# A change to a kernel

A Trainium2 kernel in Tile. Each change is traced through the code before it is run; then its result is given, and at the end why.

## The inputs

From the reference program:

~~~python
D_MODEL = 1024
BATCH = 1
SEQ = 1024
DEPTH = 1
DEC_BATCH = 8
DEC_SEQ = 4
PAST_LEN = 8192
PAGE_SIZE = 128
M_HEADS = 4
M_DK = D_MODEL // 8
M_DV = D_MODEL // 8
M_WIDTH = M_HEADS * M_DV
M_CHUNK = 128
A_HEADS = 8
A_KV_HEADS = 2
A_GROUP = A_HEADS // A_KV_HEADS
A_HEAD_DIM = 64
A_WIDTH = A_HEADS * A_HEAD_DIM
A_KV_WIDTH = A_KV_HEADS * A_HEAD_DIM
WINDOW = 128
ROT_DIM = A_HEAD_DIM // 4
ROPE_THETA = 500000.0
NORM_EPS = 1e-6
IN_SIZES = (M_HEADS * M_DK, M_HEADS * M_DK, M_WIDTH, M_HEADS, M_HEADS, M_WIDTH, M_WIDTH,
            A_WIDTH, A_KV_WIDTH, A_KV_WIDTH, A_WIDTH, D_MODEL, D_MODEL)
IN_COLS = sum(IN_SIZES)
kernel_name = 'hybrid_mlstm_swa_sink_step'
_drawn_inputs = setup_inputs
def setup_inputs(seed: int = 0) -> dict:
    key = jax.random.key(seed)
    ks = jax.random.split(key, 24)
    f32 = jnp.float32
    cw = min(WINDOW, PAST_LEN)
    nrm = lambda k, shape, s: jax.random.normal(k, shape, f32) * s
    b_f = jnp.linspace(3.0, 6.0, M_HEADS, dtype=f32)[None, :] + nrm(ks[17], (DEPTH, M_HEADS), 0.1)
    return {
        'x_prompt': nrm(ks[0], (BATCH, SEQ, D_MODEL), 1.0),
        'x_sample': nrm(ks[1], (DEC_BATCH, DEC_SEQ, D_MODEL), 1.0),
        'state_C': nrm(ks[2], (DEPTH, DEC_BATCH, M_HEADS, M_DK, M_DV), 1.0),
        'state_n': nrm(ks[3], (DEPTH, DEC_BATCH, M_HEADS, M_DK), 1.0),
        'state_m': jax.random.uniform(ks[4], (DEPTH, DEC_BATCH, M_HEADS), f32, 0.0, 2.0),
        'cache_k': nrm(ks[5], (DEPTH, DEC_BATCH, cw, A_KV_HEADS, A_HEAD_DIM), 1.0),
        'cache_v': nrm(ks[6], (DEPTH, DEC_BATCH, cw, A_KV_HEADS, A_HEAD_DIM), 1.0),
        'c_prompt': nrm(ks[7], (BATCH, D_MODEL), 1.0),
        'c_sample': nrm(ks[8], (DEC_BATCH, D_MODEL), 1.0),
        'w_ada': nrm(ks[9], (DEPTH, D_MODEL, 3 * D_MODEL), 0.5 * D_MODEL ** -0.5),
        'b_ada': nrm(ks[10], (DEPTH, 3 * D_MODEL), 0.02),
        'g_norm': 1.0 + nrm(ks[11], (DEPTH, D_MODEL), 0.02),
        'w_in': nrm(ks[12], (DEPTH, D_MODEL, IN_COLS), D_MODEL ** -0.5),
        'b_igate': nrm(ks[13], (DEPTH, M_HEADS), 0.1) - 1.0,
        'b_fgate': b_f,
        'g_mnorm': 1.0 + nrm(ks[14], (DEPTH, M_WIDTH), 0.02),
        'sinks': nrm(ks[15], (DEPTH, A_HEADS), 1.0),
        'w_m_out': nrm(ks[16], (DEPTH, M_WIDTH, D_MODEL), M_WIDTH ** -0.5),
        'w_a_out': nrm(ks[18], (DEPTH, A_WIDTH, D_MODEL), A_WIDTH ** -0.5),
        'w_out': nrm(ks[19], (DEPTH, D_MODEL, D_MODEL), D_MODEL ** -0.5),
        'g_final': 1.0 + nrm(ks[20], (D_MODEL,), 0.02),
    }
def setup_inputs(seed=0):
    import zlib
    import numpy as np
    out = dict(_drawn_inputs(seed))
    spreads = {}
    factors = {}
    for name, (base, spread) in spreads.items():
        noise = np.random.default_rng([zlib.crc32(name.encode()), seed]).standard_normal(out[name].shape)
        drawn = base * np.exp(spread * noise) if base else spread * noise
        out[name] = __import__('jax').numpy.asarray(drawn.astype(out[name].dtype))
    for name, factor in factors.items():
        out[name] = (out[name] * factor).astype(out[name].dtype)
    return out
~~~

## The kernel

This version passes the check below. Parts that the changes do not touch are left out, as marked.

~~~python
from contextlib import ExitStack
import numpy as np
import concourse.bacc as bacc
import concourse.bass as bass
import concourse.tile as tile
from concourse import mybir
from concourse.bass_utils import run_bass_kernel_spmd
F32 = mybir.dt.float32
F32R = mybir.dt.float32r
I32 = mybir.dt.int32
BF16 = mybir.dt.bfloat16
AF = mybir.ActivationFunctionType
ALU = mybir.AluOpType
AX = mybir.AxisListType
PSUM = bass.MemoryType.PSUM
DRAM = bass.MemoryType.DRAM
D = 1024
SEQ = 1024
NB = 8
NT = 4
NS = NB * NT
T = SEQ + NS
NH = 4
PAST = 8192
WIN = 128
EPS = 1e-6
NEG = -1e30
KT = D // 128
PIECES = ((0, 384), (384, 384), (768, 288))
GROUPS = ((0, 1, 2), (3, 4, 5), (6, 7))
C_ID, C_S9, C_TRI, C_CM, C_AM, C_TS, C_CS, C_RS, C_S32, C_BM = 0, 128, 137, 265, 393, 649, 681, 713, 745, 777
C_END = 785
def shape_constants():
# ... lines 34 to 41 left out
    s = np.arange(NS)
    ok = (s[:, None] // NT == s[None] // NT) & (s[:, None] <= s[None])
    c[:NS, C_TS:C_TS + NS] = ok
    c[:NS, C_CS:C_CS + NS] = np.where(ok, 0, NEG)
    c[:NH, C_RS:C_RS + NS] = np.where(s % NT == 0, NEG, 0)[None]
    for r in range(9):
        c[r::32, C_S9 + r] = 1
    for r in range(NS):
        c[r::32, C_S32 + r] = 1
    c[:NS, C_BM:C_BM + NB] = s[:, None] // NT == np.arange(NB)[None]
    inv = (f(500000.0) ** (-np.arange(0, 16, 2, dtype=f) / f(16))).astype(f)
    pos = np.concatenate([np.arange(SEQ), PAST + s % NT]).astype(f)
    ang = (pos[None, :] * inv[:, None]).astype(f)
    cs, sn = np.cos(ang).astype(f), np.sin(ang).astype(f)
# ... lines 56 to 62 left out
    r = np.arange(128)
    t = r % NT
    sm = np.full((128, 2, WIN + NS), NEG, f)
    for u in range(2):
        b = u * 4 + r // 32
        sm[:, u, :WIN] = np.where(np.arange(WIN)[None] > t[:, None], 0, NEG)
        sm[:, u, WIN:] = np.where((s[None] // NT == b[:, None]) & (s[None] % NT <= t[:, None]), 0, NEG)
    return c, rope, sm
def job_columns():
    o = np.cumsum([0, 512, 512, 512, 4, 4, 512, 512, 512, 128, 128, 512, 1024])
    mq, mk, mv, mi, mf, mo, mz, aq, ak, av, az, gm, ga = (int(v) for v in o)
    i = np.arange(128)
    pair = lambda g: (i // 64 * 4 + g) * 64 + i % 64
    cols = {("ak", 0): ak + i, ("av", 0): av + i}
    for g in range(4):
# ... lines 78 to 82 left out
    for d in range(KT):
        cols["ga", d] = ga + d * 128 + i
        cols["gm", d] = gm + d * 128 + i
    return cols, np.arange(mi, mi + 8), np.concatenate([pair(g) for g in range(4)])
JOBS = {n: i for i, n in enumerate(job_columns()[0])}
class Side:
    def __init__(self, limits):
        self.now = 0.0
        self.streams = {n: {"max": m, "gap": g, "wait": [], "live": [], "next": 0.0} for n, (m, g) in limits.items()}
    def add(self, stream, gen):
        self.streams[stream]["wait"].append(gen)
    def step(self, st, item):
        try:
            item[1] = self.now + next(item[0])
        except StopIteration:
            st["live"].remove(item)
    def tick(self):
        for st in self.streams.values():
            if st["wait"] and len(st["live"]) < st["max"] and self.now >= st["next"]:
                st["live"].append([st["wait"].pop(0), self.now])
                st["next"] = self.now + st["gap"]
            for item in list(st["live"]):
                if self.now >= item[1]:
                    self.step(st, item)
                    break
    def finish(self, *names):
        for n in names:
            st = self.streams[n]
            while st["wait"] or st["live"]:
                if not st["live"]:
                    st["live"].append([st["wait"].pop(0), self.now])
                item = st["live"][0]
                self.now = max(self.now, item[1])
                self.step(st, item)
def body(tc, a):
    nc = tc.nc
    with ExitStack() as ctx:
        cp = ctx.enter_context(tc.tile_pool(name="cp", bufs=1))
        sp = ctx.enter_context(tc.tile_pool(name="sp", bufs=1))
        ps = ctx.enter_context(tc.tile_pool(name="ps", bufs=1, space=PSUM))
        dp = ctx.enter_context(tc.tile_pool(name="dp", bufs=1, space=DRAM))
        def pg(shape, name):
            return ps.tile(shape, F32, tag="g", bufs=2, name=name)
        def pa(shape, name):
            return ps.tile(shape, F32, tag="a", bufs=2, name=name)
        def pb(shape, name):
            return ps.tile(shape, F32, tag="b", bufs=2, name=name)
        def po(shape, name):
            return ps.tile(shape, F32, tag="o", bufs=2, name=name)
        def zt(shape, name, dt=F32):
            return sp.tile(shape, dt, tag="z", bufs=20, name=name)
        def ht(shape, name, dt=F32):
            return sp.tile(shape, dt, tag="half", bufs=7, name=name)
        def sm(shape, name, bufs=3, dt=F32):
            return sp.tile(shape, dt, tag=name, bufs=bufs, name=name)
        V, S, G = nc.vector, nc.scalar, nc.gpsimd
        dma = nc.sync.dma_start
        side = Side({"m": (1, 0.0), "a": (2, 6.0), "x": (1, 0.0)})
        last_pe = [None]
        def in_order(ins):
            i = getattr(ins, "ins", ins)
            if last_pe[0] is not None:
                tc.add_manual_dep(i, last_pe[0].name, mybir.DependencyInfo(
                    mybir.DependencyClass.NoSync, mybir.DependencyReason.DATA), reason="order of the products")
            last_pe[0] = i
        def mm(out, lhsT, rhs, start, stop):
            n = int(np.prod(rhs.shape[1:]))
            side.now += max(n, 250) / 2400 if rhs.dtype == F32R else max(n * 4, 128) / 2400
            in_order(nc.tensor.matmul(out, lhsT, rhs, start=start, stop=stop))
        def tr(out, in_, idn):
            side.now += 0.11
            in_order(nc.tensor.transpose(out, in_, idn))
        def recip_sqrt(v, shape, name):
            yi = sm(shape, name + "_y", 2)
            w = sm(shape, name + "_w", 2)
            V.tensor_scalar(yi.bitcast(I32), v.bitcast(I32), 1, None, op0=ALU.logical_shift_right)
            V.tensor_scalar(yi.bitcast(I32), yi.bitcast(I32), -1, 0x5F3759DF, op0=ALU.mult, op1=ALU.add)
            V.tensor_scalar(v, v, -0.5, None, op0=ALU.mult)
            for _ in range(3):
                V.tensor_tensor(w, yi, yi, op=ALU.mult)
                V.tensor_tensor(w, w, v, op=ALU.mult)
                V.scalar_tensor_tensor(yi, w, 1.5, yi, op0=ALU.add, op1=ALU.mult)
            return yi
        cst = cp.tile([128, C_END], F32, name="cst")
        dma(cst[:, :C_TRI], a["cst"][:, :C_TRI])
        ident = cst[:, C_ID:C_ID + 128]
        tri = cst[:, C_TRI:C_TRI + 128]
        cmask = cst[:, C_CM:C_CM + 128]
        amask = cst[:, C_AM:C_AM + 256]
        ones = tri[:1]
        cT = ht([128, KT, 9], "cT")
        dma(cT, a["cT"])
        vec = cp.tile([128, 36], F32, name="vec")
        dma(vec, a["vec"])
        gmn, bada, gnorm = vec[:, 0:4], vec[:, 4:28], vec[:, 28:36]
        def load_x(p):
            kn = 2 if p < 2 else 3
            ts = []
            for k in range(0, KT, kn):
                m = min(kn, KT - k)
                t = zt([128, m, PIECES[p][1]], f"x{p}_{k}")
                dma(t, a[f"xT{p}"][:, k:k + m])
                ts += [t[:, i] for i in range(m)]
            return ts
        xT = [load_x(p) for p in range(3)]
        ct = ht([128, KT, 9], "ct")
        S.activation(ct, cT, AF.Tanh, scale=0.5)
        V.scalar_tensor_tensor(ct, ct, 1.0, cT, op0=ALU.add, op1=ALU.mult)
        c32 = cp.tile([128, KT, 32], F32, name="c32")
        V.memset(c32, 0.0)
        V.tensor_scalar(c32[:, :, 0:9], ct, 0.5, None, op0=ALU.mult)
        def ada_load(chunk, name):
            raws = []
            for kk in range(KT // 2):
                raw = zt([128, 2, 512], f"adar_{name}{kk}")
                dma(raw, a["w_ada"][chunk, :, 2 * kk:2 * kk + 2])
                raws.append(raw)
            return raws
        def ada_chunk(raws, name, done):
            acc = pb([128, 512], f"ada_{name}")
            for k in range(KT):
                j = 32 * (k % 4)
                mm(acc[j:j + 32], c32[:, k], raws[k // 2][:, k % 2], start=(k < 4), stop=(k >= 4))
                yield 1.0
            mS = ht([128, 512], f"adas_{name}")
            S.copy(mS, acc)
            yield 2.5
            tp = pb([128, 4, 9], f"adat_{name}")
            for j in range(4):
                mm(tp[:, j], mS[:, j * 128:(j + 1) * 128], cst[:, C_S9:C_S9 + 9], start=True, stop=True)
            done(tp)
        A = cp.tile([128, KT, 9], F32, name="A")
        B = cp.tile([128, KT, 9], F32, name="B")
        gateT = cp.tile([128, KT, 9], F32, name="gateT")
        b1 = cp.tile([128, KT], F32, name="b1")
        V.tensor_scalar(b1, bada[:, 8:16], 1.0, None, op0=ALU.add)
        V.tensor_scalar(gmn, gmn, 0.5, None, op0=ALU.mult)
        def bc9(v, j):
            return v[:, 4 * j:4 * j + 4].unsqueeze(2).to_broadcast((128, 4, 9))
        def scale_done(j):
            def f(tp):
                o = A[:, 4 * j:4 * j + 4]
                V.tensor_tensor(o, tp, bc9(b1, j), op=ALU.add)
                V.tensor_tensor(o, o, bc9(gnorm, j), op=ALU.mult)
            return f
        def shift_done(j):
            return lambda tp: V.tensor_tensor(B[:, 4 * j:4 * j + 4], tp, bc9(bada[:, 0:8], j), op=ALU.add)
        def gate_done(j):
            return lambda tp: V.tensor_tensor(gateT[:, 4 * j:4 * j + 4], tp, bc9(bada[:, 16:24], j), op=ALU.add)
        hh = sp.tile([128, KT, T], F32R, tag="hh", bufs=1, name="hh")
        hl = sp.tile([128, KT, T], F32R, tag="hl", bufs=1, name="hl")
        one = cp.tile([128, 128], F32, name="one")
        V.memset(one, 1.0)
        def x_sq(p):
            c0, n = PIECES[p]
            acc = po([128, 384], f"xs{p}")
            for k in range(KT):
                sq = ht([128, 384], "xsq")
                S.activation(sq[:, :n], xT[p][k], AF.Square)
                j = 32 * (k % 4)
                mm(acc[j:j + 32, :n], one[:, 0:32], sq[:, :n], start=(k < 4), stop=(k >= 4))
            sums = ht([128, 384], "xsum")
            S.copy(sums[:, :n], acc[:, :n])
            return sums
        def x_rs(ps_, sums):
            blocks = [(p, i, min(128, PIECES[p][1] - i * 128)) for p in ps_ for i in range(3)]
            nb = len(blocks)
            cols = pg([128, nb], f"xc{ps_[0]}")
            for j, (p, i, m) in enumerate(blocks):
                mm(cols[:m, j:j + 1], sums[p][:, i * 128:i * 128 + m], cst[:, C_S9:C_S9 + 1], start=True, stop=True)
            ssq = cp.tile([128, nb], F32, name=f"ssq{nb}")
            if m < 128:
                V.memset(ssq[:, nb - 1:nb], 1.0)
                V.tensor_scalar(ssq[:m, nb - 1:nb], cols[:m, nb - 1:nb], 1.0 / D, EPS, op0=ALU.mult, op1=ALU.add)
            full = nb - (m < 128)
            V.tensor_scalar(ssq[:, :full], cols[:, :full], 1.0 / D, EPS, op0=ALU.mult, op1=ALU.add)
            rs = recip_sqrt(ssq, [128, nb], f"xr{nb}")
            dgs = {p: ht([128, 384], f"xdg{p}") for p in ps_}
            for j, (p, i, m) in enumerate(blocks):
                V.tensor_scalar(dgs[p][:m, i * 128:i * 128 + m], ident[:m, :m], rs[:m, j:j + 1], None, op0=ALU.mult)
            return dgs
        def x_rows(p, dg):
            rows = (pa, pa, pg)[p]([128, 384], f"xb{p}")
            for i in range(3):
                m = min(128, PIECES[p][1] - i * 128)
                c = slice(i * 128, i * 128 + m)
                mm(rows[:, c], one[:m], dg[:m, c], start=True, stop=True)
            return rows
        def x_mul(p, rows, ks):
            for k in ks:
                V.tensor_tensor(xT[p][k], xT[p][k], rows[:, :PIECES[p][1]], op=ALU.mult)
        def h_part(k, p):
            c0, n = PIECES[p]
            m = n if p < 2 else 256
            x = xT[p][k]
            S.activation(x[:, :m], x[:, :m], AF.Identity, bias=B[:, k, 0:1], scale=A[:, k, 0:1])
            if p == 2:
                xv = x[:, 256:288].rearrange("p (b t) -> p b t", t=NT)
                bb = lambda m: m[:, k, 1:9].unsqueeze(2).to_broadcast((128, NB, NT))
                V.tensor_tensor(xv, xv, bb(A), op=ALU.mult)
                V.tensor_tensor(xv, xv, bb(B), op=ALU.add)
            V.tensor_copy(hh[:, k, c0:c0 + n], x)
            V.tensor_tensor(hl[:, k, c0:c0 + n], x, hh[:, k, c0:c0 + n].bitcast(F32), op=ALU.subtract)
        def weights(src, kn, name):
            raw = sp.tile([128, kn, 128], F32, tag="wr", bufs=2, name="wr_" + name)
            dma(raw, src)
            return raw, kn, name
        def split_weights(raw, kn, name, eng):
            lo = sp.tile([128, kn, 128], F32R, tag="wl", bufs=2, name="wl_" + name)
            hi = sp.tile([128, kn, 128], F32R, tag="wh", bufs=2, name="wh_" + name)
            S.copy(hi, raw)
            eng.tensor_tensor(lo, raw, hi.bitcast(F32), op=ALU.subtract)
            return hi, lo
        banks = [pg]
        def piece(w, rh, rl, kn, name, p, evac):
            wh, wl = w
            c0, n = PIECES[p]
            banks.append(banks.pop(0))
            acc = banks[-1]([128, 384], f"g_{name}{p}")
            o = acc[:, :n]
            for k in range(kn):
# ... lines 304 to 306 left out
                if k < kn - 1:
                    side.tick()
            evac(p, acc, c0, n)
            side.tick()
        h_hi = lambda k, c0, n: hh[:, k, c0:c0 + n]
        h_lo = lambda k, c0, n: hl[:, k, c0:c0 + n]
        ready, loaded = {}, {}
        def preload(n):
            if n[0] in ("w_mo", "w_ao"):
                loaded[n] = weights(a[n[0]][n[1]], 4, f"{n[0]}{n[1]}")
            else:
                loaded[n] = weights(a["w1"][JOBS[n]], KT, f"{n[0]}{n[1]}")
        def prefetch(n, eng=V):
            if n is not None and n not in ready:
                if n not in loaded:
                    preload(n)
                ready[n] = split_weights(*loaded.pop(n), eng)
        order = []
        def job_part(n, p, evac, rh=h_hi, rl=h_lo, kn=KT):
            piece(ready[n], rh, rl, kn, f"{n[0]}{n[1]}", p, evac)
        def job(n, evac, rh=h_hi, rl=h_lo, kn=KT):
            prefetch(n)
            i = order.index(n)
            prefetch(order[i + 1] if i + 1 < len(order) else None)
            for p in range(3):
                job_part(n, p, evac, rh, rl, kn)
            del ready[n]
        def gate_load():
            w = ht([128, KT, 32], "wg")
            G.memset(w, 0.0)
            dma(w[:, :, 0:8], a["wg"])
            bias = cp.tile([128, 8], F32, name="gbias")
            dma(bias[:, 0:4], a["b_igate"].to_broadcast((128, 4)))
            dma(bias[:, 4:8], a["b_fgate"].to_broadcast((128, 4)))
            return w, bias
        def gate_piece(w, zg, p):
            c0, n = PIECES[p]
            acc = pg([128, 384], f"gg{p}")
            for k in range(KT):
                j = 32 * (k % 4)
                mm(acc[j:j + 32, :n], w[:, k], xT[p][k], start=(k < 4), stop=(k >= 4))
            S.copy(zg[:, c0:c0 + n], acc[:, :n])
        st = {}
        def gates(zg, bias):
# ... lines 351 to 354 left out
            ig = cp.tile([128, 36], F32, name="ig")
            x = cp.tile([128, 36], F32, name="fx")
# ... lines 357 to 362 left out
            e = cp.tile([128, 36], F32, name="fe")
            S.activation(e, x, AF.Abs)
            S.activation(e, e, AF.Exp, scale=-1.0)
            r = cp.tile([128, 36], F32, name="fr")
            q = cp.tile([128, 36], F32, name="fq")
            lf = cp.tile([128, 36], F32, name="lf")
# ... lines 369 to 382 left out
            an = cp.tile([128, 36], F32, name="an")
# ... lines 384 to 395 left out
            aTs = cp.tile([NH, NS], F32, name="aTs")
            bTs = cp.tile([NH, NS], F32, name="bTs")
# ... lines 398 to 407 left out
            row = cp.tile([1, 64], F32, name="row")
            V.tensor_copy(row, rp[:1, 0:64])
            am, bl = row[:, 0:32], row[:, 32:64]
            d0 = cp.tile([1, 32], F32, name="d0")
            d1 = cp.tile([1, 32], F32, name="d1")
# ... lines 413 to 418 left out
            mn = cp.tile([1, 32], F32, name="mn")
            V.tensor_tensor_scan(mn, d0, d1, 0.0, ALU.add, ALU.max)
            dma(a["m_p"], mn.rearrange("p (h c) -> p h c", c=8)[:, :, 7])
            mr = cp.tile([1, 64], F32, name="mr")
# ... lines 423 to 430 left out
            bcs = cp.tile([128, 65], F32, name="bcs")
# ... lines 432 to 436 left out
            nmd = dp.tile([32, 128], F32, name="nmd")
            wid = dp.tile([32, 128], F32, name="wid")
            dma(nmd, nm)
            dma(wid, wi)
            wend = cp.tile([128, 32], F32, name="wend")
            V.tensor_tensor(wend, an[:, 0:32], bcs[:, 0:32], op=ALU.subtract)
            S.activation(wend, wend, AF.Exp)
            dec = cp.tile([128, 32], F32, name="dec")
# ... lines 445 to 451 left out
            fl = cp.tile([128, 32], F32, name="fl")
            V.tensor_copy(fl, fp[:, 0:32])
            m0 = cp.tile([NH, NB], F32, name="m0")
            dma(m0, a["m0T"])
            cms = cp.tile([NH, NS], F32, name="cms")
# ... lines 457 to 460 left out
            sx = cp.tile([NH, 3, NS], F32, name="sx")
# ... lines 462 to 467 left out
            mle = cp.tile([NH, NS], F32, name="mle")
# ... lines 469 to 472 left out
            sxd = dp.tile([NH, 3, NS], F32, name="sxd")
            dma(sxd, sx)
            sxb = cp.tile([128, NH, 3, NS], F32, name="sxb")
# ... lines 476 to 480 left out
            fls = cp.tile([NS, 8], F32, name="fls")
            V.tensor_copy(fls, fq[:NS, 0:8])
            wes = cp.tile([NS, 4], F32, name="wes")
# ... lines 484 to 486 left out
        at = {}
        shuf = [8, 9, 10, 11, 12, 13, 14, 15, 0, 1, 2, 3, 4, 5, 6, 7] + list(range(16, 32))
        def attention_begin():
# ... lines 490 to 495 left out
            at["sink"] = cp.tile([128, 2, 4], F32, name="sink")
            dma(at["sink"], a["sinks"].to_broadcast((128, 8)).rearrange("p (k g) -> p k g", g=4))
            at["qpad"] = cp.tile([128, NB, 2, 4, NT], F32, name="qpad")
            G.memset(at["qpad"], 0.0)
            at["kTs"] = cp.tile([128, NS], F32, name="kTs")
            at["vns"] = cp.tile([NS, 128], F32, name="vns")
            at["kns"] = cp.tile([NS, 128], F32, name="kns")
        def rope(x, c0, n):
            t = ht([128, 384], "ropet")[:, :n]
            V.stream_shuffle(t, x, shuf)
            V.tensor_tensor(t, t, at["sin"][:, c0:c0 + n], op=ALU.mult)
            G.tensor_tensor(x, x, at["cos"][:, c0:c0 + n], op=ALU.mult)
            V.tensor_tensor(x, x, t, op=ALU.add)
# ... lines 509 to 522 left out
        def ev_av(p, acc, c0, n):
            if p == 0:
                at["vT"] = zt([128, T], "vT")
            V.tensor_copy(at["vT"][:, c0:c0 + n], acc[:, :n])
        def kv_turn():
            kT, vT, vn, kns, vns = (at.pop(n) if n in ("kt2", "vT") else at[n] for n in ("kt2", "vT", "vn", "kns", "vns"))
            for u in range(2):
                tp = pb([128, 4, 128], f"vtp{u}")
                for j in range(4):
                    tr(tp[:, j], vT[:, (u * 4 + j) * 128:(u * 4 + j + 1) * 128], ident)
                S.copy(vn[:, u * 4:u * 4 + 4], tp)
                yield 6.0
            tp = pb([128, 3, 128], "kvtp")
            tr(tp[:, 0], kT[:, 128:256], ident)
            tr(tp[:NS, 1], kT[:, 256:288], ident)
            tr(tp[:NS, 2], vT[:, SEQ:T], ident)
            kl = ht([128, 128], "kl")
            V.tensor_copy(kl, tp[:, 0])
            V.tensor_copy(kns, tp[:NS, 1])
            V.tensor_copy(vns, tp[:NS, 2])
            dma(a["k_p"], kl)
            dma(a["v_p"], vn[:, 7])
            dma(a["k_s"][0:124], a["cache_k"][4:128])
            dma(a["v_s"][0:124], a["cache_v"][4:128])
            dma(a["k_s"][124:128].rearrange("t b e -> b t e"), kns)
            dma(a["v_s"][124:128].rearrange("t b e -> b t e"), vns)
# ... lines 549 to 606 left out
            def ev_q(p, acc, c0, n):
                q = ht([128, 384], "aq")
                S.activation(q[:, :n], acc[:, :n], AF.Copy, scale=0.125)
                rope(q[:, :n], c0, n)
                m = n if p < 2 else 256
                c = slice(c0, c0 + m)
                for kv, r in enumerate(half_rows):
                    S.copy(qk[kv][r, c], q[r, :m])
                    V.tensor_tensor(qk[kv][half_rows[1 - kv], c], q[r, :m], qk[kv][r, c].bitcast(F32), op=ALU.subtract)
                    if p == 2:
                        G.tensor_copy(at["qpad"][r, :, kv, g], q[r, 256:288].rearrange("p (b t) -> p b t", t=NT))
            def ev_z(p, acc, c0, n):
                t = ht([128, 384], "zt")
                S.activation(t[:, :n], acc[:, :n], AF.Tanh, scale=0.5)
                V.scalar_tensor_tensor(s[:, c0:c0 + n], t[:, :n], 1.0, acc[:, :n], op0=ALU.add, op1=ALU.mult)
# ... lines 622 to 626 left out
        def sample_attention():
# ... lines 628 to 630 left out
            sinkr = cp.tile([128, 1], F32, name="sinkr")
# ... lines 632 to 651 left out
            mx = cp.tile([128, 2], F32, name="mxs")
# ... lines 653 to 655 left out
            nmx = cp.tile([128, 4], F32, name="nmxs")
            V.tensor_scalar(nmx[:, 0:2], mx, -1.0, None, op0=ALU.mult)
            V.tensor_scalar(nmx[:, 2:4], nmx[:, 0:2], sinkr, None, op0=ALU.add)
            den = cp.tile([128, 2], F32, name="dens")
# ... lines 660 to 686 left out
        qs = cp.tile([128, NH, NS], F32, name="qs")
        ks = cp.tile([128, NH, NS], F32, name="ks")
        vs = cp.tile([128, NH, NS], F32, name="vs")
        def factors(dot, fl_, ssq, shape, name):
            den = sm(shape, name + "den", 2)
            V.scalar_tensor_tensor(den, dot, -1.0, dot, op0=ALU.mult, op1=ALU.max)
            V.tensor_tensor(den, den, fl_, op=ALU.max)
            V.reciprocal(den, den)
            v = sm(shape, name + "v", 2)
            V.tensor_tensor(v, den, den, op=ALU.mult)
            V.tensor_tensor(v, v, ssq, op=ALU.mult)
            V.tensor_scalar(v, v, 1.0 / 128, EPS, op0=ALU.mult, op1=ALU.add)
            r = recip_sqrt(v, shape, name + "r")
            V.tensor_tensor(den, den, r, op=ALU.mult)
            return den
        def head_jobs(h):
            q = zt([128, SEQ], f"mq{h}")
            k = zt([128, SEQ], f"mk{h}")
            v = zt([128, SEQ], f"mv{h}")
            def keep(dst, smp, scale, eng):
                def ev(p, acc, c0, n):
                    m = n if p < 2 else 256
                    for o, i in ((dst[:, c0:c0 + m], acc[:, :m]),) + (((smp[:, h], acc[:, 256:288]),) if p == 2 else ()):
                        if eng == "v":
                            V.tensor_copy(o, i)
                        else:
                            S.activation(o, i, AF.Copy, scale=scale)
                return ev
# ... lines 715 to 718 left out
            def ev_o(p, acc, c0, n):
                S.activation(gt[:, c0:c0 + n], acc[:, :n], AF.Tanh, scale=0.5)
            def ev_z(p, acc, c0, n):
                t = ht([128, 384], "mzt")
                S.activation(t[:, :n], acc[:, :n], AF.Tanh, scale=0.5)
                V.scalar_tensor_tensor(t[:, :n], t[:, :n], 1.0, acc[:, :n], op0=ALU.add, op1=ALU.mult)
                go = gt[:, c0:c0 + n]
                V.scalar_tensor_tensor(go, go, 1.0, t[:, :n], op0=ALU.add, op1=ALU.mult)
# ... lines 727 to 731 left out
        def head(h, q, k, v, gt):
            an, wend, dec, fl = st["an"], st["wend"], st["dec"], st["fl"]
            C = [None]
# ... lines 735 to 763 left out
            def stage_b(p):
# ... lines 765 to 767 left out
                S_ = pa([128, 3, 128], f"S{h}_{p}")
# ... lines 769 to 803 left out
            def stage_d(p):
                cs = GROUPS[p]
                m = len(cs)
                c0, w = cs[0] * 128, m * 128
                ns = w_.pop(p)
                ty = pb([128, 3, 128], f"ty{h}_{p}")
                for i in range(m):
                    tr(ty[:, i], ns[:, i, 0:128], ident)
                V.scalar_tensor_tensor(gt[:, c0:c0 + w], ty[:, :m].rearrange("p c e -> p (c e)"), gmn[:, h:h + 1],
                                       gt[:, c0:c0 + w], op0=ALU.mult, op1=ALU.mult)
# ... lines 814 to 820 left out
        def sample_head(h):
# ... lines 822 to 836 left out
            S_ = pa([128, NS], f"sS{h}")
# ... lines 838 to 849 left out
            V.tensor_tensor(vf, vn.unsqueeze(1).to_broadcast((NS, NB, 129)),
                            wm.unsqueeze(2).to_broadcast((NS, NB, 129)), op=ALU.mult)
            vm = zt([96, NB, 129], f"vm{h}", F32R)
            S.copy(vm[0:32], vf)
            V.tensor_tensor(vm[32:64], vf, vm[0:32].bitcast(F32), op=ALU.subtract)
            V.tensor_copy(vm[64:96], vf)
            yield 9.0
            num = po([128, 129], f"sn{h}")
            for b in range(NB):
                j = b % 4 * 32
                mm(num[j:j + 32], qf[:, b * NS:(b + 1) * NS], Cs[:, b], start=(b < 4), stop=(b >= 4 and j > 0))
            mm(num[:NS], et, vn, start=False, stop=True)
            ns4 = ht([128, 129], "sns4")
            S.copy(ns4, num)
            G.tensor_tensor(Cs, Cs, sxb[:, h, 2, 0:NB].unsqueeze(2).to_broadcast((128, NB, 129)), op=ALU.mult)
            yield 0.0
            Cf, vmf = Cs.rearrange("p b e -> p (b e)"), vm.rearrange("p b e -> p (b e)")
            for b0 in range(0, 1032, 344):
                up = pa([128, 344], f"sU{h}_{b0}")
                mm(up, kn, vmf[:, b0:b0 + 344], start=True, stop=True)
                V.tensor_tensor(Cf[:, b0:b0 + 344], Cf[:, b0:b0 + 344], up, op=ALU.add)
                yield 3.0
            dma(a["C_s"][h], Cs[:, :, 0:128])
            dma(a["n_s"][:, h], Cs[:, :, 128])
            tot = po([128, 129], f"st{h}")
            mm(tot[:NS], cst[:, C_S32:C_S32 + NS], ns4, start=True, stop=True)
            ns = ht([NS, 129], "sns")
            S.copy(ns, tot[:NS])
# ... lines 878 to 881 left out
            V.tensor_scalar(ns[:, 0:128], ns[:, 0:128], f, None, op0=ALU.mult)
            yield 13.0
            ty = pb([128, NS], f"sty{h}")
            tr(ty, ns[:, 0:128], ident[:NS, :NS])
            ys = ym[h][:, SEQ:T]
            V.scalar_tensor_tensor(ys, ty, gmn[:, h:h + 1], ys, op0=ALU.mult, op1=ALU.mult)
        def split(y, name):
            his, los = [], []
            for k in range(4):
                hi = zt([128, T], f"{name}h{k}", F32R)
                lo = zt([128, T], f"{name}l{k}", F32R)
                S.copy(hi, y[k])
                V.tensor_tensor(lo, y[k], hi.bitcast(F32), op=ALU.subtract)
                his.append(hi)
                los.append(lo)
                y[k] = None
            return his, los
        u = [None] * KT
        ts = {}
        def gate_job(gname, d):
            ts[gname, d] = tt = []
            def ev(p, acc, c0, n):
                t = ht([128, 384], f"{gname}t{d}_{p}")
                S.activation(t[:, :n], acc[:, :n], AF.Tanh, scale=0.5)
                tt.append(t)
            job((gname, d), ev)
        def att_out(d, y):
            u[d] = zt([128, T], f"u{d}")
            tt = ts.pop(("ga", d))
            job(("w_ao", d), lambda p, acc, c0, n: V.scalar_tensor_tensor(
                u[d][:, c0:c0 + n], tt[p][:, :n], 1.0, acc[:, :n], op0=ALU.add, op1=ALU.mult),
                lambda k, c0, n: y[0][k][:, c0:c0 + n], lambda k, c0, n: y[1][k][:, c0:c0 + n], 4)
        def mem_out(d, y):
            tt = ts.pop(("gm", d))
            def ev(p, acc, c0, n):
                t, us = tt[p][:, :n], u[d][:, c0:c0 + n]
                V.scalar_tensor_tensor(t, t, 1.0, acc[:, :n], op0=ALU.add, op1=ALU.mult)
                (G if d > 5 else V).tensor_tensor(us, us, t, op=ALU.add)
            job(("w_mo", d), ev, lambda k, c0, n: y[0][k][:, c0:c0 + n], lambda k, c0, n: y[1][k][:, c0:c0 + n], 4)
        order += [("ak", 0), ("av", 0)]
        for h in range(NH):
            order += [(n, h) for n in ("aq", "az", "mq", "mk", "mv", "mo", "mz")]
        for gn, wn in (("ga", "w_ao"), ("gm", "w_mo")):
            for d in range(KT - 2):
                order += [(gn, d), (wn, d)]
            order += [(gn, KT - 2), (gn, KT - 1), (wn, KT - 2), (wn, KT - 1)]
        def run(gen):
            for _ in gen:
                pass
        steps = lambda g, n: [next(g, None) for _ in range(n)]
        def pair(ks, p, accs):
            c0, n = PIECES[p]
            for k in ks:
                for job_, acc in zip(order[:2], accs):
                    wh, wl = ready[job_]
                    o = acc[:, :n]
                    mm(o, wh[:, k], h_hi(k, c0, n), start=(k == 0), stop=False)
                    mm(o, wh[:, k], h_lo(k, c0, n), start=False, stop=False)
                    mm(o, wl[:, k], h_hi(k, c0, n), start=False, stop=(k == KT - 1))
        def pair_end(p, accs):
            c0, n = PIECES[p]
            ev_ak(p, accs[0], c0, n)
            ev_av(p, accs[1], c0, n)
        half = range(4), range(4, KT)
        sc0 = ada_chunk(ada_load(2, "sc0"), "sc0", scale_done(0))
        sh0 = ada_chunk(ada_load(0, "sh0"), "sh0", shift_done(0))
        preload(order[0])
        preload(order[1])
        sc1 = ada_chunk(ada_load(3, "sc1"), "sc1", scale_done(1))
        sh1 = ada_chunk(ada_load(1, "sh1"), "sh1", shift_done(1))
        sums = {0: x_sq(0)}
        dgs = x_rs((0,), sums)
        sums[1] = x_sq(1)
        rows = {0: x_rows(0, dgs[0])}
        x_mul(0, rows[0], range(KT))
        sums[2] = x_sq(2)
        dgs.update(x_rs((1, 2), sums))
        steps(sc0, 9)
        for p in (1, 2):
            rows[p] = x_rows(p, dgs[p])
        x_mul(1, rows[1], half[0])
        run(sc0)
        x_mul(2, rows[2], half[0])
        prefetch(order[0], G)
        run(sh0)
        acc = [(pg([128, 384], "g_ak0"), pg([128, 384], "g_av0")),
               (po([128, 384], "g_ak1"), pa([128, 384], "g_av1")),
               (pa([128, 384], "g_ak2"), po([128, 384], "g_av2"))]
        for k in half[0]:
            h_part(k, 0)
            if k == 0:
                prefetch(order[1])
        pair(half[0], 0, acc[0])
        for k in half[0]:
            h_part(k, 1)
        x_mul(1, rows[1], half[1])
        steps(sc1, 9)
        pair(half[0], 1, acc[1])
        for k in half[0]:
            h_part(k, 2)
        run(sc1)
        steps(sh1, 9)
        x_mul(2, rows[2], half[1])
        pair((0, 1), 2, acc[2])
        run(sh1)
        pair((2, 3), 2, acc[2])
        attention_begin()
        wg, gbias = gate_load()
        preload(order[2])
        dma(cst[:, C_TRI:], a["cst"][:, C_TRI:])
        for p in range(3):
            for k in half[1]:
                h_part(k, p)
            if p == 1:
                prefetch(order[2])
            if p:
                pair_end(p - 1, acc[p - 1])
            pair(half[1], p, acc[p])
        pair_end(2, acc[2])
        zg = zt([128, T], "zg")
        for p in range(3):
            gate_piece(wg, zg, p)
        side.add("m", gates(zg, gbias))
        side.add("a", kv_turn())
        gbs = []
        def gate_rows():
            gbs.append(zt([128, D], "gbc", F32))
            gbs.append(zt([128, D], "gsb", F32))
            for k in range(KT):
                lp = ht([128, 160], "glp")
                V.tensor_copy(lp[:, 0:128], gateT[:, k, 0:1].to_broadcast((128, 128)))
                V.tensor_copy(lp[:, 128:160].rearrange("p (b t) -> p b t", t=NT),
                              gateT[:, k, 1:9].unsqueeze(2).to_broadcast((128, NB, NT)))
                yield 8.0
                gp = pb([128, 256], f"gbp{k}")
                mm(gp[:, 0:128], lp[:, 0:128], ident, start=True, stop=True)
                mm(gp[:NS, 128:256], lp[:, 128:160], ident, start=True, stop=True)
                S.activation(gbs[0][:, k * 128:(k + 1) * 128], gp[:, 0:128], AF.Copy, scale=0.25)
                S.activation(gbs[1][:NS, k * 128:(k + 1) * 128], gp[:NS, 128:256], AF.Copy, scale=0.25)
                yield 6.0
        def ada_gate():
            for j in range(2):
                raws = ada_load(4 + j, f"ga{j}")
                yield 10.5
                yield from ada_chunk(raws, f"ga{j}", gate_done(j))
        for h in range(NH):
            if h == 1:
                side.add("x", ada_gate())
            queries(h)
            if h == NH - 1:
                side.add("a", sample_attention())
            head_jobs(h)
        yax = ymx = None
        for n, d in order[2 + 7 * NH:2 + 7 * NH + 2 * KT]:
            if n == "ga":
                gate_job("ga", d)
            else:
                if d == 0:
                    side.finish("a", "x")
                    yax = split(ya, "ya")
                att_out(d, yax)
        rest = order[2 + 7 * NH + 2 * KT:]
        for n, d in rest[:-2]:
            if n == "gm":
                gate_job("gm", d)
            else:
                if d == 0:
                    side.finish("m")
                    banks[:] = [pg, pg, pa, pa]
                    ymx = split(ym, "ym")
                if d == 1:
                    side.add("x", gate_rows())
                mem_out(d, ymx)
        side.finish("x")
        gbc, gsb = gbs
        for n in rest[-2:]:
            prefetch(n)
        wo_h = sp.tile([128, KT, D], F32R, tag="hh", bufs=1, name="wo_h")
        wo_l = sp.tile([128, KT, D], F32R, tag="hl", bufs=1, name="wo_l")
        for k in range(KT):
            raw = zt([128, D], f"wo{k}") if k % 2 else sp.tile([128, D], F32, tag="wr", bufs=2, name=f"wo{k}")
            dma(raw, a["w_out"][k * 128:(k + 1) * 128])
            S.copy(wo_h[:, k], raw)
            (G if k in (2, 5) else V).tensor_tensor(wo_l[:, k], raw, wo_h[:, k].bitcast(F32), op=ALU.subtract)
        for n, d in rest[-2:]:
            mem_out(d, ymx)
        gf = zt([128, D], "gf", F32)
        dma(gf, a["g_final"].to_broadcast((128, D)))
        def residual(tb, n):
            xb = zt([128, D], f"xr{tb}", F32)
            dma(xb[:n], a["x_prompt"][tb * 128:tb * 128 + 128] if tb < 8 else a["x_sample"])
            return xb
        def add_part(xb, src, gb, n, cf, ss):
            t = ht([128, 512], "fot")[:n, :cf.stop - cf.start]
            V.tensor_tensor(t, src, gb[:n, cf], op=ALU.mult)
            V.tensor_tensor(xb[:n, cf], xb[:n, cf], t, op=ALU.add)
            jk = ht([128, 512], "fjk", BF16)
            S.activation(jk[:n, :cf.stop - cf.start], xb[:n, cf], AF.Square, accum_out=ss)
        def last_norm(tb, xb, n, ss, parts):
# ... lines 1081 to 1085 left out
            r = recip_sqrt(v[:n], [n, 1], f"fr{n}")
            yo = a["y_p"][tb * 128:tb * 128 + 128] if tb < 8 else a["y_s"]
            lo, hi = slice(0, 512), slice(512, D)
            if tb == 7:
                V.tensor_tensor(xb[:n, lo], xb[:n, lo], gf[:n, lo], op=ALU.mult)
                S.activation(xb[:n, lo], xb[:n, lo], AF.Copy, scale=r)
            else:
                V.scalar_tensor_tensor(xb[:n, lo], xb[:n, lo], r, gf[:n, lo], op0=ALU.mult, op1=ALU.mult)
            dma(yo[:, lo], xb[:n, lo])
            V.scalar_tensor_tensor(xb[:n, hi], xb[:n, hi], r, gf[:n, hi], op0=ALU.mult, op1=ALU.mult)
            dma(yo[:, hi], xb[:n, hi])
        def sample_rows():
            xb = residual(8, NS)
            acc = [po([128, 512], f"fo8_{f}") for f in range(2)]
            for kq in range(0, KT, 4):
                raws = []
                for k in range(kq, kq + 4):
                    raws.append(zt([128, D], f"wos{k}"))
                    dma(raws[-1], a["w_out"][k * 128:(k + 1) * 128])
                yield
                for f in range(2):
                    for j in range(4):
                        mm(acc[f][32 * j:32 * j + 32], u[kq + j][:, SEQ:T], raws[j][:, f * 512:f * 512 + 512],
                           start=(kq == 0), stop=(kq > 0))
            ss = sm([128, 3], "fss", 2)
            for f in range(2):
                t = ht([128, 512], "fo8s")[:NS]
                S.copy(t, acc[f][0:32])
                for j in (32, 64, 96):
                    V.tensor_tensor(t, acc[f][j:j + 32], t, op=ALU.add)
                add_part(xb, t, gsb, NS, slice(f * 512, f * 512 + 512), ss[:NS, f:f + 1])
            last_norm(8, xb, NS, ss, (0, 1))
        rows8 = sample_rows()
        for tb in range(8):
# ... lines 1120 to 1123 left out
            uh = sp.tile([128, KT, 128], F32R, tag="wh", bufs=2, name=f"uh{tb}")
            ul = sp.tile([128, KT, 128], F32R, tag="wl", bufs=2, name=f"ul{tb}")
# ... lines 1126 to 1129 left out
            ss = sm([128, 3], "fss", 2)
            parts = ((0, 512), (512, 256), (768, 256)) if tb == 7 else ((0, 512), (512, 512))
            for f, (p0, pn) in enumerate(parts):
                cf = slice(p0, p0 + pn)
                acc = pg([128, 512], f"fo{tb}_{f}")
                o = acc[:, :pn]
                for k in range(KT):
                    mm(o, uh[:, k], wo_h[:, k, cf], start=(k == 0), stop=False)
                    mm(o, uh[:, k], wo_l[:, k, cf], start=False, stop=False)
                    mm(o, ul[:, k], wo_h[:, k, cf], start=False, stop=(k == KT - 1))
                add_part(xb, o, gbc, 128, cf, ss[:, f:f + 1])
            last_norm(tb, xb, 128, ss, parts)
OUTS = {
    "y_p": (SEQ, D), "y_s": (NS, D), "C_p": (NH, 128, 128), "n_p": (128, NH), "m_p": (1, NH),
    "k_p": (128, 128), "v_p": (128, 128), "C_s": (NH, 128, NB, 128), "n_s": (128, NH, NB), "m_s": (NH, NB),
    "k_s": (128, NB, 128), "v_s": (128, NB, 128),
}
def lay_out(i):
    f = np.ascontiguousarray
    cols, gcols, arows = job_columns()
    w = np.asarray(i["w_in"])[0]
    tiles = lambda m, kn: m.reshape(kn, 128, -1, 128).transpose(2, 1, 0, 3)
    cst, rope, smask = shape_constants()
    c = np.concatenate([np.asarray(i["c_prompt"]), np.asarray(i["c_sample"])])
    sinks = np.asarray(i["sinks"])[0]
    r = np.arange(128)
    x = np.concatenate([np.asarray(i["x_prompt"])[0], np.asarray(i["x_sample"]).reshape(NS, D)])
    xt = x.T.reshape(8, 128, T).transpose(1, 0, 2)
    d = {
        "xT0": xt[:, :, 0:384], "xT1": xt[:, :, 384:768], "xT2": xt[:, :, 768:T],
        "cst": cst, "rope": rope, "smask": smask,
        "vec": np.concatenate([np.asarray(i["g_mnorm"])[0].reshape(4, 128).T,
                               np.asarray(i["b_ada"])[0].reshape(24, 128).T,
                               np.asarray(i["g_norm"])[0].reshape(8, 128).T], 1),
        "cT": c.T.reshape(8, 128, 9).transpose(1, 0, 2),
        "x_prompt": np.asarray(i["x_prompt"])[0], "x_sample": np.asarray(i["x_sample"]).reshape(NS, D),
        "w_ada": np.asarray(i["w_ada"])[0].reshape(8, 128, 6, 512).transpose(2, 1, 0, 3),
        "w1": tiles(w[:, np.concatenate(list(cols.values()))], 8),
        "wg": w[:, gcols].reshape(8, 128, 8).transpose(1, 0, 2),
        "w_ao": tiles(np.asarray(i["w_a_out"])[0][arows], 4),
        "w_mo": tiles(np.asarray(i["w_m_out"])[0], 4),
        "w_out": np.asarray(i["w_out"])[0],
        "b_igate": np.asarray(i["b_igate"]), "b_fgate": np.asarray(i["b_fgate"]),
        "sinks": np.asarray(i["sinks"]), "sink_rows": sinks[r % 32 // 4][:, None],
        "g_final": np.asarray(i["g_final"])[None],
        "m0T": np.asarray(i["state_m"])[0].T,
        "state_C": np.asarray(i["state_C"])[0].transpose(1, 2, 0, 3),
        "state_n": np.asarray(i["state_n"])[0].transpose(2, 1, 0),
        "cache_k": np.asarray(i["cache_k"])[0].reshape(NB, 128, 128).transpose(1, 0, 2),
        "cache_v": np.asarray(i["cache_v"])[0].reshape(NB, 128, 128).transpose(1, 0, 2),
    }
    return {k: f(v) for k, v in d.items()}
def build(d):
    nc = bacc.Bacc("TRN2", target_bir_lowering=False, num_devices=1)
    aps = {}
    for k, v in d.items():
        aps[k] = nc.dram_tensor(k, v.shape, mybir.dt.from_np(v.dtype), kind="ExternalInput").ap()
    for k, s in OUTS.items():
        aps[k] = nc.dram_tensor(k, s, F32, kind="ExternalOutput").ap()
    with tile.TileContext(nc) as tc:
        body(tc, aps)
    return nc
def unpack(r):
    kv = lambda t: np.ascontiguousarray(t.transpose(1, 0, 2)).reshape(1, NB, 128, 2, 64)
    f = np.ascontiguousarray
    return (
        r["y_p"].reshape(1, SEQ, D), r["y_s"].reshape(NB, NT, D),
        r["C_p"].reshape(1, 1, NH, 128, 128), f(r["n_p"].T).reshape(1, 1, NH, 128), r["m_p"].reshape(1, 1, NH),
        r["k_p"].reshape(1, 1, 128, 2, 64), r["v_p"].reshape(1, 1, 128, 2, 64),
        f(r["C_s"].transpose(2, 0, 1, 3))[None], f(r["n_s"].transpose(2, 1, 0))[None], f(r["m_s"].T)[None],
        kv(r["k_s"]), kv(r["v_s"]),
    )
def kernel(**inputs):
    d = lay_out(inputs)
    nc = build(d)
    r = run_bass_kernel_spmd(nc, [d], core_ids=[0])
    return unpack(r.results[0])
~~~

## The check

Each version is built for the chip and then run in the instruction-level simulator with its race detector on. The run must end, and the outputs must be finite and agree with the reference within bounds. A version can fail by a data race, a semaphore race, a deadlock, NaN or inf, wrong values, a read of memory that it has not written, or a refusal by the build. The simulator fills memory that was never written with NaN and refuses most reads of bytes that still belong to an earlier tile. Tile gives a tile its slot at its first write; tiles of one tag take their slots in the order in which the code first writes them, while other ready work may be reordered; a deadlock over slots is found when the kernel is built.

## Change 1, to the kernel above

~~~diff
--- before.py
+++ after.py
@@ -145,9 +145,9 @@
                 tc.add_manual_dep(i, last_pe[0].name, mybir.DependencyInfo(
                     mybir.DependencyClass.NoSync, mybir.DependencyReason.DATA), reason="order of the products")
             last_pe[0] = i
-        def mm(out, lhsT, rhs, start, stop):
+        def mm(out, lhsT, rhs, start, stop, share=1):
             n = int(np.prod(rhs.shape[1:]))
-            side.now += max(n, 250) / 2400 if rhs.dtype == F32R else max(n * 4, 128) / 2400
+            side.now += max(n, 250) / 2400 if rhs.dtype == F32R else max(n * 4 // share, 128) / 2400
             in_order(nc.tensor.matmul(out, lhsT, rhs, start=start, stop=stop))
         def tr(out, in_, idn):
             side.now += 0.11
@@ -172,9 +172,9 @@
         ones = tri[:1]
         cT = ht([128, KT, 9], "cT")
         dma(cT, a["cT"])
-        vec = cp.tile([128, 36], F32, name="vec")
+        vec = cp.tile([128, 28], F32, name="vec")
         dma(vec, a["vec"])
-        gmn, bada, gnorm = vec[:, 0:4], vec[:, 4:28], vec[:, 28:36]
+        gmn, bada, gnorm = vec[:, 0:4], vec[:, 4:20], vec[:, 20:28]
         def load_x(p):
             kn = 2 if p < 2 else 3
             ts = []
@@ -198,22 +198,24 @@
                 dma(raw, a["w_ada"][chunk, :, 2 * kk:2 * kk + 2])
                 raws.append(raw)
             return raws
-        def ada_chunk(raws, name, done):
+        def ada_rows(raws, name, mS):
             acc = pb([128, 512], f"ada_{name}")
-            for k in range(KT):
-                j = 32 * (k % 4)
-                mm(acc[j:j + 32], c32[:, k], raws[k // 2][:, k % 2], start=(k < 4), stop=(k >= 4))
-                yield 1.0
-            mS = ht([128, 512], f"adas_{name}")
+            for k0 in (0, 4):
+                for k in range(k0, k0 + 4):
+                    j = 32 * (k % 4)
+                    mm(acc[j:j + 32], c32[:, k], raws[k // 2][:, k % 2], start=(k < 4), stop=(k >= 4), share=4)
+                yield 2.0
             S.copy(mS, acc)
             yield 2.5
+        def ada_chunk(raws, name, done):
+            mS = ht([128, 512], f"adas_{name}")
+            yield from ada_rows(raws, name, mS)
             tp = pb([128, 4, 9], f"adat_{name}")
             for j in range(4):
                 mm(tp[:, j], mS[:, j * 128:(j + 1) * 128], cst[:, C_S9:C_S9 + 9], start=True, stop=True)
             done(tp)
         A = cp.tile([128, KT, 9], F32, name="A")
         B = cp.tile([128, KT, 9], F32, name="B")
-        gateT = cp.tile([128, KT, 9], F32, name="gateT")
         b1 = cp.tile([128, KT], F32, name="b1")
         V.tensor_scalar(b1, bada[:, 8:16], 1.0, None, op0=ALU.add)
         V.tensor_scalar(gmn, gmn, 0.5, None, op0=ALU.mult)
@@ -227,8 +229,6 @@
             return f
         def shift_done(j):
             return lambda tp: V.tensor_tensor(B[:, 4 * j:4 * j + 4], tp, bc9(bada[:, 0:8], j), op=ALU.add)
-        def gate_done(j):
-            return lambda tp: V.tensor_tensor(gateT[:, 4 * j:4 * j + 4], tp, bc9(bada[:, 16:24], j), op=ALU.add)
         hh = sp.tile([128, KT, T], F32R, tag="hh", bufs=1, name="hh")
         hl = sp.tile([128, KT, T], F32R, tag="hl", bufs=1, name="hl")
         one = cp.tile([128, 128], F32, name="one")
@@ -956,7 +956,7 @@
         x_mul(0, rows[0], range(KT))
         sums[2] = x_sq(2)
         dgs.update(x_rs((1, 2), sums))
-        steps(sc0, 9)
+        steps(sc0, 3)
         for p in (1, 2):
             rows[p] = x_rows(p, dgs[p])
         x_mul(1, rows[1], half[0])
@@ -975,12 +975,12 @@
         for k in half[0]:
             h_part(k, 1)
         x_mul(1, rows[1], half[1])
-        steps(sc1, 9)
+        steps(sc1, 3)
         pair(half[0], 1, acc[1])
         for k in half[0]:
             h_part(k, 2)
         run(sc1)
-        steps(sh1, 9)
+        steps(sh1, 3)
         x_mul(2, rows[2], half[1])
         pair((0, 1), 2, acc[2])
         run(sh1)
@@ -1003,27 +1003,33 @@
             gate_piece(wg, zg, p)
         side.add("m", gates(zg, gbias))
         side.add("a", kv_turn())
-        gbs = []
+        gbs, gate_sums = [], []
         def gate_rows():
-            gbs.append(zt([128, D], "gbc", F32))
-            gbs.append(zt([128, D], "gsb", F32))
-            for k in range(KT):
-                lp = ht([128, 160], "glp")
-                V.tensor_copy(lp[:, 0:128], gateT[:, k, 0:1].to_broadcast((128, 128)))
-                V.tensor_copy(lp[:, 128:160].rearrange("p (b t) -> p b t", t=NT),
-                              gateT[:, k, 1:9].unsqueeze(2).to_broadcast((128, NB, NT)))
-                yield 8.0
-                gp = pb([128, 256], f"gbp{k}")
-                mm(gp[:, 0:128], lp[:, 0:128], ident, start=True, stop=True)
-                mm(gp[:NS, 128:256], lp[:, 128:160], ident, start=True, stop=True)
-                S.activation(gbs[0][:, k * 128:(k + 1) * 128], gp[:, 0:128], AF.Copy, scale=0.25)
-                S.activation(gbs[1][:NS, k * 128:(k + 1) * 128], gp[:NS, 128:256], AF.Copy, scale=0.25)
-                yield 6.0
+            pick = cp.tile([128, 160], F32, name="pick")
+            s9 = cst[:, C_S9:C_S9 + 9]
+            V.tensor_copy(pick[:, 0:128], s9[:, 0:1].to_broadcast((128, 128)))
+            V.tensor_copy(pick[:, 128:160].rearrange("p (b t) -> p b t", t=NT),
+                          s9[:, 1:9].unsqueeze(2).to_broadcast((128, NB, NT)))
+            for name, n, c in (("gbc", 128, slice(0, 128)), ("gsb", NS, slice(128, 160))):
+                gb = zt([128, D], name, F32)
+                gbs.append(gb)
+                dma(gb[:n], a["b_gate"].to_broadcast((n, D)))
+                V.tensor_scalar(gb[:n], gb[:n], 0.25, None, op0=ALU.mult)
+                yield 4.0
+                for j in range(2):
+                    o = gb[:n, j * 512:(j + 1) * 512]
+                    gp = pb([128, 512], f"{name}{j}")
+                    mm(gp[:n], pick[:, c], gate_sums[j], start=True, stop=True)
+                    V.scalar_tensor_tensor(o, gp[:n], 0.25, o, op0=ALU.mult, op1=ALU.add)
+                    yield 4.0
         def ada_gate():
             for j in range(2):
                 raws = ada_load(4 + j, f"ga{j}")
+                if j == 0:
+                    both = zt([128, 2, 512], "gsums")
+                    gate_sums.extend(both[:, i] for i in range(2))
                 yield 10.5
-                yield from ada_chunk(raws, f"ga{j}", gate_done(j))
+                yield from ada_rows(raws, f"ga{j}", gate_sums[j])
         for h in range(NH):
             if h == 1:
                 side.add("x", ada_gate())
@@ -1159,10 +1165,11 @@
         "xT0": xt[:, :, 0:384], "xT1": xt[:, :, 384:768], "xT2": xt[:, :, 768:T],
         "cst": cst, "rope": rope, "smask": smask,
         "vec": np.concatenate([np.asarray(i["g_mnorm"])[0].reshape(4, 128).T,
-                               np.asarray(i["b_ada"])[0].reshape(24, 128).T,
+                               np.asarray(i["b_ada"])[0, :2 * D].reshape(16, 128).T,
                                np.asarray(i["g_norm"])[0].reshape(8, 128).T], 1),
         "cT": c.T.reshape(8, 128, 9).transpose(1, 0, 2),
         "x_prompt": np.asarray(i["x_prompt"])[0], "x_sample": np.asarray(i["x_sample"]).reshape(NS, D),
+        "b_gate": np.asarray(i["b_ada"])[:, 2 * D:],
         "w_ada": np.asarray(i["w_ada"])[0].reshape(8, 128, 6, 512).transpose(2, 1, 0, 3),
         "w1": tiles(w[:, np.concatenate(list(cols.values()))], 8),
         "wg": w[:, gcols].reshape(8, 128, 8).transpose(1, 0, 2),
~~~

### Trace

1. Hunks, in order.
 - `mm` gains `share`, which divides only the `side.now` estimate.
 - `vec` shrinks to [128, 28], with `bada` at 4:20 and `gnorm` at 20:28.
 - `ada_chunk` is split: `ada_rows` (tag "b" bank, copy into `mS`) and the "adat" products.
 - `gateT` and `gate_done` are removed.
 - Three `steps(..., 9)` become `steps(..., 3)`.
 - `gate_rows` now has `pick` ([128, 160] in `cp`), "gbc"/"gsb" filled by DMA from `b_gate`, and four tag "b" products.
 - `ada_gate` gains a `zt` tile "gsums" [128, 2, 512], one slot of tag "z" (bufs=20).
 - `lay_out` cuts `b_ada` to 2·D for `vec` and adds `b_gate`.

2. `vec` width. The host concatenates 4 + 16 + 8 = 28 columns. `shift_done` reads `bada[:, 0:8]` (vec 4:12), `b1` reads `bada[:, 8:16]` (vec 12:20), and `gnorm` is 20:28. The only reader of `bada[:, 16:24]` was `gate_done`, which is gone. The layout agrees.

3. `ada_rows` step count. Yields: after k=0..3, after k=4..7, and after `S.copy`, three in all. `steps(sc0, 3)` therefore stops just after the copy, as nine did before (8 + 1). In `ada_chunk`, `ht` is now called before the products, but its first write is still the copy. Bank use is unchanged: k=0..3 start quadrants 0, 32, 64, 96 and k=4..7 add to them.

4. Value of the new gate. `gate_sums[j]` row 32q+r holds the partial sum of condition row r; rows 9..31 of each quadrant are zero because `c32` was memset. `pick[:, 0:128]` repeats `s9[:, 0]`, which is 1 on partitions 0, 32, 64, 96, so the product puts the total of row 0 on all 128 partitions. Columns 128+4b+t repeat `s9[:, 1+b]`, giving sample b. The evacuation computes 0.25·sum + 0.25·bias, equal to the old 0.25·(sum + bias). Chunks 4 and 5 cover columns 2048..3071, and `b_gate` is the same range. C_S9 (128..136) lies in the first `cst` load, below C_TRI = 137, so it is written before `pick` copies it.

5. Legality of the new operands. `gp` is 512 fp32, one 2 KiB bank, within the limit the Trainium skill's PSUM page gives for one matmul. `scalar_tensor_tensor` takes one PSUM tensor and one SBUF tensor; all start at partition 0. For "gsb" the output is `gp[:32]`, written and read on 32 partitions only. `b_gate` (1, 1024) is broadcast as `g_final` is. No fault of operand appears.

6. Could the `cp` growth matter? Out go 288 (gateT) and 32 (vec) bytes, in come 640 (pick): +320 bytes per partition. The total includes left-out tiles, so it cannot be formed exactly.

7. Lifetime of "gsums". Its first write is `S.copy(mS, acc)` for j=0, in stream "x", started at h=1. The stream is finished no later than `side.finish("a", "x")`, which stands before `yax = split(ya, "ya")`. Its last read is the "gsb" product in `gate_rows`, added only at `if d == 1` of the `w_mo` jobs. Before, `gateT` spanned this gap in `cp` and held no z slot. So one z slot is now held through the whole ga/w_ao phase. Does tag "z" have a slot to spare there?

8. Count z at the end of that phase. `yax` is 4 hi + 4 lo tiles by `zt`: 8. `att_out` makes `u[d] = zt([128, T], ...)` for d=0..7, and all are kept for the output product: 8. `ym[0..3]`, written by the head jobs and read only later by `split(ym, "ym")`, add 4 if they are z tiles; `queries`, `head_jobs` and the rest are partly left out, including the line that allocates `gt`.

9. Can `ym` live elsewhere? Each spans T = 1056 columns (`gt[:, c0:c0+n]`, `ym[h][:, SEQ:T]`), 4224 bytes in fp32, 16896 for four. Printed tags: hh + hl 67584, z 20·4224 = 84480, half at least 7·2048 = 14336, wr + wl + wh 24576; sum 190976. The skill's SBUF page gives about 208 KiB usable, leaving about 21,900. Printed `cp` tiles of the passing version (cst 3140, c32 1024, sxb 1536, qpad 1024, qs/ks/vs 1536, vns/kns 1024, seven gate tiles 1008, A/B/gateT 864, one 512 and smaller ones) already exceed 12000. Under 10000 remain, so four fp32 tiles do not fit outside z. Raising "half" to 4224 bytes would cost 15232 more, which does not fit either. A narrower dtype is not excluded by the printed lines, but the fp32 hi/lo split of `y[k]` makes it improbable. So `ym` is taken as z.

10. The sum without the change: 8 + 8 + 4 = 20, exactly `bufs=20`. With "gsums": 21. Run the last trips. At `att_out(5)`: 8 + 6 + 4 + 1 = 19. At `att_out(6)`: 20, full. At `att_out(7)`, u7's first write is the evacuation of piece 0, and it needs a 21st slot.

11. Can a slot free up in time? The holders are:
 - `yax` tiles: every k is read by pieces 1 and 2 of `w_ao` 7. Piece 2's accumulator comes from tag "g" with two slots (`banks` is still `[pg]`), which pieces 0 and 1 hold until their evacuations; both evacuations write u7, so both wait for its slot and neither "g" slot is released.
 - u0..u6: read in the `w_mo` jobs and later.
 - `ym`: read in `split(ym, ...)`, whose his/los tiles need z slots behind u7 in the tag's write order.
 - "gsums": read by `gate_rows` products, which `in_order` chains after the `w_ao` 7 products.
 Every holder waits, directly or through the chain, on u7's write. The cycle is closed.

12. Does the later phase matter? At the `w_mo` jobs with `gate_rows`: 8 ymx + 8 u + gbc + gsb + gsums = 19, which fits, but it lies behind the stop.

13. Forecast. Values, shapes and operands hold. The fault met first is the z slot kept by "gsums" across the w_ao jobs, 21 live tiles for 20 slots at u7, found when slots are assigned. The remaining doubt is the unseen allocation of `ym`. A deadlock over slots is expected.

Verdict before the run: it deadlocks (chance of passing: 10 in 100).

### Result

The version deadlocked.

~~~text
DeadlockException: Deadlock detected!
Tile wh_w_mo0_6910 (needed by I-6911, InstTensorCopy from kernel.py::293) is waiting for a slot of tag 'wh' of pool 'sp' (bufs=2); all of that tag's slots are held by wh_gm0_6862, wh_w_ao7_6813.
Tile u7_6858 (needed by I-6878, InstTensorScalarPtr from kernel.py::911) is waiting for a slot of tag 'z' of pool 'sp' (bufs=20); all of that tag's slots are held by gsums_1804, mg0_1579, mg1_2808, mg2_3967, mg3_5215, u0_5609, u1_5896, u2_6085, u3_6272, u4_6447, u5_6586, u6_6809, yah0_5593, yah1_5597, yah2_5601, yah3_5605, yal0_5594, yal1_5598, yal2_5602, yal3_5606.
Tile wr_w_mo1_7061 (needed by I-7062, InstDMACopy from kernel.py::288) is waiting for a slot of tag 'wr' of pool 'sp' (bufs=2); all of that tag's slots are held by wr_gm1_7010, wr_w_mo0_6907.
Tile g_w_ao72_6893 (needed by I-6894, InstMatmult from kernel.py::151) is waiting for a slot of tag 'g' of pool 'ps' (bufs=2); all of that tag's slots are held by g_w_ao70_6865, g_w_ao71_6879.
If the tiles on a line above must be live at the same time, raise bufs= for their tag or give some of them another tag.
  line 1211, in kernel: nc = build(d)
  line 1196, in build: with tile.TileContext(nc) as tc:
~~~

## Trying a fix

Steps 7, 8 and 10 found it: `u7` waits on tag "z" (bufs=20), held by `gsums`, `mg0` to `mg3`, `u0` to `u6` and eight `yah`/`yal` tiles. The sums must survive the `w_ao` jobs outside SBUF; pool `dp` costs no slot.

~~~diff
--- before.py
+++ after.py
@@ -1006,4 +1006,6 @@
         gbs, gate_sums = [], []
         def gate_rows():
+            both = zt([128, 2, 512], "gsums")
+            dma(both, gate_sums[0])
             pick = cp.tile([128, 160], F32, name="pick")
             s9 = cst[:, C_S9:C_S9 + 9]
@@ -1020,15 +1022,16 @@
                     o = gb[:n, j * 512:(j + 1) * 512]
                     gp = pb([128, 512], f"{name}{j}")
-                    mm(gp[:n], pick[:, c], gate_sums[j], start=True, stop=True)
+                    mm(gp[:n], pick[:, c], both[:, j], start=True, stop=True)
                     V.scalar_tensor_tensor(o, gp[:n], 0.25, o, op0=ALU.mult, op1=ALU.add)
                     yield 4.0
         def ada_gate():
+            gsd = dp.tile([128, 2, 512], F32, name="gsd")
+            gate_sums.append(gsd)
             for j in range(2):
                 raws = ada_load(4 + j, f"ga{j}")
-                if j == 0:
-                    both = zt([128, 2, 512], "gsums")
-                    gate_sums.extend(both[:, i] for i in range(2))
                 yield 10.5
-                yield from ada_rows(raws, f"ga{j}", gate_sums[j])
+                mS = ht([128, 512], f"adas_ga{j}")
+                yield from ada_rows(raws, f"ga{j}", mS)
+                dma(gsd[:, j], mS)
         for h in range(NH):
             if h == 1:
~~~

At `u7` the z count returns to 20. The reload comes after `split(ym, "ym")`, where 8 `u`, 8 `ymx`, `gsums`, `gbc` and `gsb` make 19. Each `mS` uses a "half" slot as before the change, now until its DMA ends. The remaining risks are the 320 extra bytes in `cp`, whose full total is not printed, and the slicing of a DRAM tile. Both look small. Chance of passing: 88 in 100.

The patched version passed the check.

The run confirms that with the sums parked in the DRAM tile `gsd` the slots close and the values agree; the patched version was not run on a chip. The patch cures the fault and keeps the new gate products, at the price of a store and a reload. The cause overstates with "must survive the `w_ao` jobs outside SBUF": `gateT` crossed them in `cp`, which is in SBUF. No run tried `gsums` there.

## Why change 1 failed

The tiles of one tag that are live together must fit its `bufs`, unless one of them can be released without the write that waits; the message states the first half. Before the change this phase filled tag "z" exactly, and `gateT` crossed it in `cp`, outside that count.

On a chip. The build stops while the instructions are being ordered, so no program exists and nothing reaches a chip.

On a chip. The build stops while the instructions are being ordered, so no program exists and nothing reaches a chip.

The trace in hindsight. The forecast was right, by the real cause. Steps 7, 8, 10 and 11 decided it. Recounted and correct: 19 slots at `att_out(5)`, 20 at `att_out(6)`, 190976 bytes of printed tags, +320 bytes of `cp`.

One clause is false: step 8 says that `ym` is "read only later by `split(ym, "ym")`", but `sample_head` also reads and rewrites `ym[h][:, SEQ:T]`; the count of 4 tiles does not change.

Steps 8 and 9 inferred the place of `ym` from a byte sum, since its allocation is left out; the names `mg0`..`mg3` among the "z" holders settle that doubt. The failing version never ran, so its values were untested; the patched version ran with the same gate products and passed.

To carry over. When a change moves a value that lives across phases from a tile of its own into a shared pool tag, count every tile of that tag alive at the fullest point of the span, and check whether any holder can be released without the write that is waiting.
